# A change to a kernel

A Trainium2 kernel in Tile for eight cores. Each change is traced through the code before it is run; then its result is given, and at the end why.

## The inputs

From the reference program:

~~~python
D_MODEL = 2048
BATCH = 1
SEQ = 256
DEPTH = 2
N_MIXERS = 2
HGRN_EXPAND = 128
HGRN_HEADS = D_MODEL // HGRN_EXPAND
HGRN_F_DIM = HGRN_HEADS * HGRN_EXPAND
HGRN_I_DIM = D_MODEL
HGRN_HEAD_I = HGRN_I_DIM // HGRN_HEADS
CHUNK = 64
CONV_WIDTH = 3
D_FF = 5632
EPS = 1e-6
N_HGRN = (DEPTH + 1) // 2
N_SC = DEPTH // 2
kernel_name = "hgrn2_shortconv_interleaved_trunk"
_drawn_inputs = setup_float32
def setup_float32(seed: int = 0) -> dict:
    key = jax.random.key(0)
    ks = jax.random.split(key, 16)
    f32 = jnp.float32
    def w(k, shape, fan_in):
        return jax.random.normal(k, shape, f32) * (fan_in ** -0.5)
    def gain(k, shape):
        return 1.0 + 0.02 * jax.random.normal(k, shape, f32)
    return {
        "x": jax.random.normal(ks[0], (BATCH, SEQ, D_MODEL), f32),
        "norm_mix": gain(ks[1], (DEPTH, D_MODEL)),
        "norm_ffn": gain(ks[2], (DEPTH, D_MODEL)),
        "hgrn_w_in": w(ks[3], (N_HGRN, D_MODEL, 2 * HGRN_F_DIM + 2 * HGRN_I_DIM), D_MODEL),
        "hgrn_lb_table": 0.1 * jax.random.normal(ks[4], (DEPTH + 1, HGRN_F_DIM), f32),
        "hgrn_out_norm": gain(ks[5], (N_HGRN, HGRN_I_DIM)),
        "hgrn_w_out": w(ks[6], (N_HGRN, HGRN_I_DIM, D_MODEL), HGRN_I_DIM),
        "sc_w_in": w(ks[7], (N_SC, D_MODEL, 3 * D_MODEL), D_MODEL),
        "sc_conv": w(ks[8], (N_SC, CONV_WIDTH, D_MODEL), CONV_WIDTH),
        "sc_w_out": w(ks[9], (N_SC, D_MODEL, D_MODEL), D_MODEL),
        "ffn_w_up": w(ks[10], (DEPTH, D_MODEL, 2 * D_FF), D_MODEL),
        "ffn_conv": w(ks[11], (DEPTH, CONV_WIDTH, 2 * D_FF), CONV_WIDTH),
        "ffn_w_down": w(ks[12], (DEPTH, D_FF, D_MODEL), D_FF),
        "final_norm": gain(ks[13], (D_MODEL,)),
    }
def setup_float32(seed=0):
    import zlib
    import numpy as np
    out = dict(_drawn_inputs(seed))
    spreads = {}
    factors = {'hgrn_lb_table': 7.612, 'hgrn_out_norm': 3.49, 'final_norm': 7.726, 'norm_ffn': 5.137}
    for name, (base, spread) in spreads.items():
        noise = np.random.default_rng([zlib.crc32(name.encode()), seed]).standard_normal(out[name].shape)
        drawn = base * np.exp(spread * noise) if base else spread * noise
        out[name] = __import__('jax').numpy.asarray(drawn.astype(out[name].dtype))
    for name, factor in factors.items():
        out[name] = (out[name] * factor).astype(out[name].dtype)
    return out
def setup_inputs():
    return {k: jnp.asarray(v).astype(jnp.bfloat16) for k, v in setup_float32(0).items()}
~~~

## The kernel

This version passes the check below. Parts that the changes do not touch are left out, as marked.

~~~python
import numpy as np
import ml_dtypes
from concourse import bass, mybir
A = mybir.AluOpType
F = mybir.ActivationFunctionType
X = mybir.AxisListType.X
BF = mybir.dt.bfloat16
F32 = mybir.dt.float32
ALL = ("core_a", "core_b", "hbm")
LEVELS = (64, 32, 16, 8)
EPS = 1e-6
FMIN = 2.0e-9
WARM = 7
DEPTH_Q = 3
def input_shard_spec():
    return {
        "hgrn_lb_table": (None, ALL),
        "hgrn_out_norm": (None, ALL),
        "hgrn_w_out": (None, None, ALL),
        "sc_conv": (None, None, ALL),
        "sc_w_out": (None, None, ALL),
        "norm_ffn": (None, ALL),
        "final_norm": (ALL,),
        "ffn_w_down": (None, ALL, None),
    }
def _constants():
    t = np.arange(128)
    T, U = t[:, None], t[None, :]
    def pre(m):
        return ((T <= U) & (T // m == U // m)).astype(np.float32)
    def suf(m):
        return ((T > U) & (T // m == U // m)).astype(np.float32)
    cols, masks = [], []
    for m in LEVELS:
        right = t[(t // m) % 2 == 1]
        left = t[(t // m) % 2 == 0]
        cols += [pre(m)[:, right], suf(m)[:, left]]
        is_left = ((t // m) % 2 == 0)[:, None]
        masks.append((is_left & (T // (2 * m) == right[None, :] // (2 * m))).astype(np.float32))
    base = np.where((U % 8) >= 4, pre(4), -suf(4))
    cols += [base, pre(128), suf(128)]
    masks.append(((T // 8 == U // 8) & (T <= U)).astype(np.float32))
    c = np.concatenate(cols + masks, axis=1).astype(ml_dtypes.bfloat16)
    return np.eye(128, dtype=np.float32).astype(ml_dtypes.bfloat16), c
def kernel(tc, ins, outs):
    nc = tc.nc
    te, ve, se, ge, sy = nc.tensor, nc.vector, nc.scalar, nc.gpsimd, nc.sync
    ident_np, const_np = _constants()
    ident_d = nc.inline_tensor(ident_np, name="ident_const")
    const_d = nc.inline_tensor(const_np, name="hier_const")
    NCC = const_np.shape[1]
    with (
        tc.sbuf_pool(name="wp", bufs=1) as wp,
        tc.sbuf_pool(name="sb", bufs=1) as sb,
        tc.sbuf_pool(name="ov", bufs=1) as ov,
        tc.psum_pool(name="ps", bufs=1) as pp,
    ):
        def T(shape, dt, name, bufs=1):
            return sb.tile(shape, dt, name=name, tag=name, bufs=bufs)
        def W(shape, name, off):
            return wp.tile(shape, BF, name=name, offset=off)
        cursor = {"e": 0, "l": 0}
        late = {}
        def nbytes(shape, dt):
            n = 4 if dt == F32 else 2
            for d in shape[1:]:
                n *= d
            return (n + 31) // 32 * 32
        def E(shape, dt, name, alias=None):
            off = cursor["e"] if alias is None else late[alias][0]
            if alias is None:
                cursor["e"] += nbytes(shape, dt)
            late[name] = (off,)
            return ov.tile(shape, dt, name=name, offset=off)
        def L(shape, dt, name, bufs=1):
            b = nbytes(shape, dt)
            if ("L", name) not in late:
                late["L", name] = [cursor["l"], 0]
                cursor["l"] += b * bufs
            st = late["L", name]
            off = st[0] + (st[1] % bufs) * b
            st[1] += 1
            return ov.tile(shape, dt, name=f"{name}_{st[1]}", offset=off)
        def acc(name):
            return pp.tile([128, 512], F32, name=name, tag="acc", bufs=6)
        def sm(name, dt=F32):
            return pp.tile([128, 512 if dt == F32 else 1024], dt, name=name, tag="sm", bufs=2)
        recv = {}
        for h in range(2):
            recv["o", h] = T([128, 8, 258], BF, f"rv_o{h}")
            recv["h", h] = T([128, 8, 258], BF, f"rv_h{h}")
            recv["h2", h] = T([128, 8, 258], BF, f"rv_g{h}")
            recv["a2a", h] = T([128, 8, 256], BF, f"rv_a{h}")
        ident = T([128, 128], BF, "ident")
        ident32 = T([128, 128], F32, "ident32")
        cst = E([128, NCC], BF, "cst")
# ... lines 97 to 102 left out
        lv = T([128, 82], F32, "lv")
        hres = T([128, 2, 256], F32, "hres")
        queue = []
        def ld(dst, src):
            i = sy.dma_start(out=dst, in_=src)
            if len(queue) >= 22:
                tc.add_manual_dep(
                    i.ins, queue[-DEPTH_Q].ins.name,
                    mybir.DependencyInfo(mybir.DependencyClass.Sync, mybir.DependencyReason.DATA),
                    reason="keep the load queue short",
                )
            queue.append(i)
        groups = [list(range(8))]
        all_recv = [t[:] for t in recv.values()]
        with tc.manual_schedule(), tc.collective(replica_groups=groups, shared_outs=all_recv, sems=16) as cc:
            slot = [0]
            def send(dst, src, a2a=False):
                s = cc.sems[slot[0]]
                slot[0] += 1
                if a2a:
                    inc = cc.remote_dma_broadcast_einops(dst[:], src[:], remote_sem=s, rearrange="R p S f -> S p R f")
                else:
                    inc = cc.remote_dma_broadcast_einops(dst[:], src[:], remote_sem=s, repeat="R p f -> S p R f")
                cc.wait_inc(s, inc, acquire=[dst[:]])
            xin = E([128, 2, 2048], BF, "xin")
            for c in range(2):
# ... lines 129 to 148 left out
            ld(xo[:], ins["x"][0].rearrange("(h t) f -> t h f", t=128)[:, :, bass.ds(pid * 256, 256)])
            def rows(r0, n, src):
                ge.dma_start(out=lvr[r0:r0 + n, :], in_=src)
            def late_rows(part, gpid):
                if part == 0:
                    rows(0, 2, ins["hgrn_out_norm"][0, :].rearrange("(r p) -> r p", p=128))
# ... lines 155 to 187 left out
            for h in range(2):
                for b in range(4):
                    px = pp.tile([128, 4, 128], BF, name="px", tag="acc", bufs=6)
# ... lines 191 to 208 left out
            def rs_from(ss, name, width=1):
                ms = T([128, width], F32, name + "_ms", 2)
                ve.tensor_scalar(out=ms[:], in0=ss, scalar1=1.0 / 2048, scalar2=EPS, op0=A.mult, op1=A.add)
                r = T([128, width], F32, name + "_rs", 2)
                ge.tensor_tensor(out=r[:], in0=ms[:], in1=mhalf[:, 0:1].to_broadcast([128, width]), op=A.pow)
                return r
            def bcast_rs(col, dst):
                p = sm("pb")
                te.matmul(p[:, 0:128], col.to_broadcast([128, 128]), ident32[:], start=True, stop=True)
                se.activation(out=dst, in_=p[:, 0:128], func=F.Copy)
# ... lines 219 to 283 left out
            NB = 512
# ... lines 285 to 291 left out
            def decay(h):
# ... lines 293 to 311 left out
                else:
                    p2 = sm("psuf")
                    te.matmul(p2[:, 0:256], cst[:, NB + 256:NB + 384], hi[h][:], start=True, stop=False)
                    te.matmul(p2[:, 0:256], cst[:, NB + 256:NB + 384], lo[h][:], start=False, stop=True)
                    se.activation(out=ksuf[:], in_=p2[:, 0:256], func=F.Exp)
            decay(0)
            decay(1)
            pg = [acc("pg0"), acc("pg1")]
            def g_proj(h):
                for j in range(2):
                    for k in range(16):
                        te.matmul(pg[h][:, j * 128:(j + 1) * 128], wparts["g"][:, k, j * 128:(j + 1) * 128],
                                  xT[:, k, h * 128:(h + 1) * 128], start=k == 0, stop=k == 15)
            gr = E([128, 2, 256], F32, "gr", "sq_junk")
            sgg = E([128, 2, 256], BF, "sgg")
            def col(i):
                return lv[:, i:i + 1]
            MK = NB + 384
            qs = [E([128, 4, 2, 64], BF, f"qs{h}") for h in range(2)]
# ... lines 331 to 335 left out
            def mults(h):
                qh = qa[:, :, h * 128:(h + 1) * 128]
                for li, m in enumerate(LEVELS):
                    o = li * 128
                    ve.tensor_tensor(
                        out=qs[h][:, li].rearrange("p h (b m) -> p h b m", m=m),
                        in0=qh.rearrange("p h (b two m) -> p h b two m", two=2, m=m)[:, :, :, 1, :],
                        in1=elv[h][:, :, o:o + 64].rearrange("p h (b m) -> p h b m", m=m), op=A.mult)
                    ve.tensor_tensor(
                        out=ksz[h][:, li].rearrange("p h (b two m) -> p h b two m", two=2, m=m)[:, :, :, 0, :],
                        in0=kk[h][:].rearrange("p h (b two m) -> p h b two m", two=2, m=m)[:, :, :, 0, :],
                        in1=elv[h][:, :, o + 64:o + 128].rearrange("p h (b m) -> p h b m", m=m), op=A.mult)
                ve.tensor_tensor(out=qb[h][:], in0=qh, in1=eq[h][:], op=A.mult)
                ve.tensor_tensor(out=kb[h][:], in0=kk[h][:], in1=ek[h][:], op=A.mult)
                if h == 0:
                    ve.tensor_tensor(out=kw[:], in0=kT[0][:], in1=ksuf[:], op=A.mult)
                else:
                    ve.tensor_tensor(out=qpre[:], in0=qh, in1=epre[:], op=A.mult)
            def amat(h):
                for j in range(2):
                    pa = acc("pa")
                    for li in range(4):
                        te.matmul(pa[:, li * 64:(li + 1) * 64], ksz[h][:, li, j, :], qs[h][:, li, j, :], start=True, stop=True)
                    te.matmul(pa[:, 256:384], kb[h][:, j, :], qb[h][:, j, :], start=True, stop=True)
                    ve.tensor_tensor(out=at[h][:, j, :], in0=pa[:, 0:384], in1=cst[:, MK:MK + 384], op=A.mult)
                if h == 0:
                    pst = sm("pst")
                    for j in range(2):
                        te.matmul(pst[:, j * 128:(j + 1) * 128], kw[:, j * 128:(j + 1) * 128], va[0][:, j * 128:(j + 1) * 128], start=True, stop=True)
                    se.activation(out=sbf[:], in_=pst[:, 0:256].rearrange("p (j v) -> p j v", j=2), func=F.Copy)
            def msg_tile():
                return T([128, 258], BF, "msg", 4)
            def stat(sqt, msg):
                p = sm("pstat")
                for j in range(2):
                    te.matmul(p[:, j:j + 1], sqt[:, j, :], ones[:], start=True, stop=True)
                ve.tensor_copy(out=msg[:, 256:258], in_=p[:, 0:2])
            def omat(h):
                po = acc("po")
                for j in range(2):
                    v_ = va[h][:, j * 128:(j + 1) * 128]
                    oj = po[:, j * 128:(j + 1) * 128]
                    te.matmul(oj, v_, at[h][:, j, 256:384], start=True, stop=False)
                    if h == 1:
                        te.matmul(oj, sbf[:, j, :], qpre[:, j, :], start=False, stop=False)
                    for li, m in enumerate(LEVELS):
                        te.matmul(oj.rearrange("p (b two m) -> p b two m", two=2, m=m)[:, :, 1, :], v_,
                                  at[h][:, j, li * 64:(li + 1) * 64].rearrange("p (b m) -> p b m", m=m),
                                  start=False, stop=li == 3)
                msg = msg_tile()
                sqt = T([128, 2, 128], BF, "sqt", 2)
                pov = po[:, 0:256].rearrange("p (j t) -> p j t", j=2)
                se.activation(out=sqt[:], in_=pov, func=F.Square)
                for j in range(2):
                    ve.scalar_tensor_tensor(out=msg[:, j * 128:(j + 1) * 128], in0=po[:, j * 128:(j + 1) * 128],
                                            scalar=col(j), in1=sgg[:, j, h * 128:(h + 1) * 128], op0=A.mult, op1=A.mult)
                stat(sqt, msg)
                send(recv["o", h], msg)
            def gate(h):
                hs = slice(h * 128, (h + 1) * 128)
                ve.tensor_tensor(out=gr[:, :, hs], in0=pg[h][:, 0:256].rearrange("p (j t) -> p j t", j=2),
                                 in1=rsxB[:, hs].unsqueeze(1).to_broadcast([128, 2, 128]), op=A.mult)
                se.activation(out=sgg[:, :, hs], in_=gr[:, :, hs], func=F.Silu)
            g_proj(0)
            mults(0)
            amat(0)
            gate(0)
            g_proj(1)
            plv = sm("plv", BF)
            te.transpose(plv[:, 0:82], lvr[:, :], ident[0:82, 0:82])
            ve.tensor_copy(out=lv[:], in_=plv[:, 0:82])
            omat(0)
            mults(1)
            amat(1)
            gate(1)
            omat(1)
            us = L([128, 11, 258], F32, "us")
            wrem = L([128, 2048], BF, "wrem")
            act = [L([128, 6, 128], BF, f"act{h}") for h in range(2)]
            us2 = L([128, 2, 258], F32, "us2")
            def late_zeros():
                for h in range(2):
                    ge.memset(act[h][64:128, 5, :], 0.0)
                ge.memset(wrem[64:128, :], 0.0)
                ge.memset(us[:, :, 0:2], 0.0)
                ge.memset(us2[:, :, 0:2], 0.0)
            rsB = {}
            def recv_rs(key, h, want_sq=False):
                st = recv[key, h][:, :, 256:258]
                ss = T([128, 1], F32, "ss", 2)
                ve.tensor_reduce(out=ss[:], in_=st, axis=mybir.AxisListType.XY, op=A.add)
                return rs_from(ss[:], "rs")
            def bcast_new(r):
                t = T([128, 128], F32, "rsBt", 4)
                bcast_rs(r[:, 0:1], t[:])
                return t
            def push_h(h, c0, key):
                hv = hres[:, :, h * 128:(h + 1) * 128]
                sqt = T([128, 2, 128], BF, "sqt", 2)
                se.activation(out=sqt[:], in_=hv, func=F.Square)
                msg = msg_tile()
                for j in range(2):
                    ve.tensor_scalar(out=msg[:, j * 128:(j + 1) * 128], in0=hres[:, j, h * 128:(h + 1) * 128],
                                     scalar1=col(c0 + j), scalar2=None, op0=A.mult)
                def finish():
                    stat(sqt, msg)
                    send(recv[key, h], msg)
                return finish
            def out_proj(wt, key, h, hooks={}):
                p = acc("pout")
                for i in range(32):
                    j, k = divmod(i, 16)
                    if i in hooks:
                        hooks[i]()
                    te.matmul(p[:, j * 128:(j + 1) * 128], wt[:, k, j * 128:(j + 1) * 128],
                              recv[key, h][:, k // 2, (k % 2) * 128:(k % 2) * 128 + 128], start=k == 0, stop=k == 15)
                return p
            def load_up(l):
                wt = W([128, 16, 1472], f"w_up{l}", 47104)
                src = ins["ffn_w_up"][l].rearrange("(k p) n -> p k n", p=128)
                for c0, cn, kk_ in ((0, 256, 4), (256, 448, 2)):
                    for k0 in range(0, 16, kk_):
                        ld(wt[:, k0:k0 + kk_, c0:c0 + cn], src[:, k0:k0 + kk_, bass.ds(pid * 704 + c0, cn)])
                        ld(wt[:, k0:k0 + kk_, 768 + c0:768 + c0 + cn], src[:, k0:k0 + kk_, bass.ds(pid * 704 + 5632 + c0, cn)])
                return wt
            def load_down(l):
                wt = W([128, 5, 2048], f"w_dn{l}", 0)
                src = ins["ffn_w_down"][l]
                for k in range(5):
                    for c in range(2):
                        ld(wt[:, k, c * 1024:(c + 1) * 1024], src[k * 128:(k + 1) * 128, c * 1024:(c + 1) * 1024])
                ld(wrem[0:64, :], src[640:704, :])
                return wt
            def ffn_up_pair(l, wt, h, key, p, rbs):
                cb = 16 + 33 * l
                nb = 2 if p < 5 else 1
                ps = acc("pup")
                offs = (p * 128, 768 + p * 128) if p < 5 else (640,)
                r = recv_rs(key, h) if h not in rbs else None
                for b in range(nb):
                    for k in range(16):
                        te.matmul(ps[:, b * 128:(b + 1) * 128], wt[:, k, offs[b]:offs[b] + 128],
                                  recv[key, h][:, k // 2, (k % 2) * 128:(k % 2) * 128 + 128], start=k == 0, stop=k == 15)
                if r is not None:
                    rbs[h] = bcast_new(r)
                t0 = 2 + h * 128
                ve.tensor_tensor(out=us[:, 2 * p:2 * p + nb, t0:t0 + 128],
                                 in0=ps[:, 0:nb * 128].rearrange("p (b t) -> p b t", b=nb),
                                 in1=rbs[h][:].unsqueeze(1).to_broadcast([128, nb, 128]), op=A.mult)
                c = L([128, 2, 128], F32, "cv", 3)
                taps = []
                for b in range(nb):
                    ix = (cb + 15 * b + p, 5) if p < 5 else (cb + 30, 1)
                    taps.append([col(ix[0] + ix[1] * k) for k in range(3)])
                    se.activation(out=c[:, b, :], in_=us[:, 2 * p + b, t0:t0 + 128], func=F.Copy, scale=taps[b][2])
                def rest():
                    sg = L([128, 128], F32, "sg", 2)
                    rows_ = 128 if p < 5 else 64
                    for b in range(nb):
                        u = us[:, 2 * p + b, :]
                        for d in (1, 2):
                            ve.scalar_tensor_tensor(out=c[:, b, :], in0=u[:, t0 - d:t0 - d + 128], scalar=taps[b][2 - d],
                                                    in1=c[:, b, :], op0=A.mult, op1=A.add)
                        if b == 0:
                            se.activation(out=sg[0:rows_, :], in_=c[0:rows_, 0, :], func=F.Silu)
                    if p < 5:
                        val = c[:, 1, :]
                    else:
                        vr = L([64, 128], F32, "vr", 2)
                        se.activation(out=vr[:], in_=c[64:128, 0, :], func=F.Copy)
                        val = vr[:]
                    ve.tensor_tensor(out=act[h][0:rows_, p, :], in0=sg[0:rows_, :], in1=val, op=A.mult)
                return rest
            def ffn_down(wt, h):
                m = L([128, 8, 256], BF, "am", 2)
                for b in range(4):
                    ps = acc("pdn")
                    for jj in range(4):
                        j = 4 * b + jj
                        for k in range(6):
                            lw = wt[:, k, j * 128:(j + 1) * 128] if k < 5 else wrem[:, j * 128:(j + 1) * 128]
                            te.matmul(ps[:, jj * 128:(jj + 1) * 128], lw, act[h][:, k, :], start=k == 0, stop=k == 5)
                    dst = m[:, 2 * b:2 * b + 2, :]
                    src = ps[:].rearrange("p (s f) -> p s f", s=2)
                    if b % 2 == 0 and h == 1:
                        ve.tensor_copy(out=dst, in_=src)
                    else:
                        se.activation(out=dst, in_=src, func=F.Copy)
                    yield b
                send(recv["a2a", h], m, a2a=True)
            def reduce_a2a(h):
                eng = ge if h == 0 else ve
                r = recv["a2a", h]
                s1 = L([128, 4, 256], BF, "s1", 2)
                s2 = L([128, 2, 256], F32, "s2", 2)
                hv = hres[:, :, h * 128:(h + 1) * 128]
                eng.tensor_tensor(out=s1[:], in0=r[:, 0:4, :], in1=r[:, 4:8, :], op=A.add)
                eng.tensor_tensor(out=s2[:], in0=s1[:, 0:2, :], in1=s1[:, 2:4, :], op=A.add)
                for q in range(2):
                    eng.tensor_tensor(out=hv, in0=hv, in1=s2[:, q, :].rearrange("p (j t) -> p j t", j=2), op=A.add)
            def rem_copy(wt):
                ve.tensor_copy(out=wt[:, :, 704:768], in_=wt[:, :, 1408:1472])
            def add_mix(p, h, rb):
                pv_ = p[:, 0:256].rearrange("p (j t) -> p j t", j=2)
                hv = hres[:, :, h * 128:(h + 1) * 128]
                if rb is not None:
                    tmp = L([128, 2, 128], F32, "mixt", 2)
                    ve.tensor_tensor(out=tmp[:], in0=pv_, in1=rb[:].unsqueeze(1).to_broadcast([128, 2, 128]), op=A.mult)
                    pv_ = tmp[:]
                ve.tensor_tensor(out=hv, in0=hv, in1=pv_, op=A.add)
            wup0 = load_up(0)
            def mixer_out(wt, scaled, c0):
                fin = None
                for h in range(2):
                    r = recv_rs("o", h) if scaled else None
                    box = []
                    hooks = {}
                    if scaled:
                        hooks[20 if h == 0 else 16] = lambda r=r, box=box: box.append(bcast_new(r))
                    if fin is not None:
                        hooks[26] = fin
                    p = out_proj(wt, "o", h, hooks)
                    add_mix(p, h, box[0] if scaled else None)
                    fin = push_h(h, c0, "h")
                fin()
            pxo = sm("pxo", BF)
            for h in range(2):
                for j in range(2):
                    te.transpose(pxo[:, (h * 2 + j) * 128:(h * 2 + j + 1) * 128], xo[:, h, j * 128:(j + 1) * 128], ident[:])
            ve.tensor_copy(out=hres[:].rearrange("p j (h t) -> p h j t", h=2),
                           in_=pxo[:, 0:512].rearrange("p (h j t) -> p h j t", h=2, j=2))
            mixer_out(wout, True, 2)
            late_zeros()
            wdn0 = load_down(0)
            scw = W([128, 16, 768], "w_sc", 20480)
            ssrc = ins["sc_w_in"][0].rearrange("(k p) n -> p k n", p=128)
            for part in (1, 2, 0):
                for k0 in range(0, 16, 4):
                    ld(scw[:, k0:k0 + 4, part * 256:(part + 1) * 256], ssrc[:, k0:k0 + 4, bass.ds(pid * 256 + part * 2048, 256)])
            sco = W([128, 16, 256], "w_sco", 94208)
            for k0 in range(0, 16, 4):
                ld(sco[:, k0:k0 + 4, :], ins["sc_w_out"][0].rearrange("(k p) n -> p k n", p=128)[:, k0:k0 + 4, :])
            def ffn(l, wup, wdn, after_a, last):
                rbs = {}
                pend = []
                def up(h, p):
                    if (h, p) == (0, 2):
                        rem_copy(wup)
                    rest = ffn_up_pair(l, wup, h, "h", p, rbs)
                    flush()
                    pend.append(rest)
                def flush():
                    while pend:
                        pend.pop(0)()
                for p in range(6):
                    up(0, p)
                    if p == 3:
                        rbs[1] = bcast_new(recv_rs("h", 1))
                flush()
                up(1, 0)
                flush()
                for b in ffn_down(wdn, 0):
                    pass
                steps = after_a()
                for p in range(1, 6):
                    up(1, p)
                    if p >= 3:
                        next(steps, None)
                flush()
                for b in ffn_down(wdn, 1):
                    next(steps, None)
                for _ in steps:
                    pass
            def after_a0():
                yield
                reduce_a2a(0)
                fin = push_h(0, 6, "h2")
                yield
                fin()
                yield
            ffn(0, wup0, wdn0, after_a0, False)
            wup1 = load_up(1)
            wdn1 = load_down(1)
            def sc_in(h, key, hooks={}):
                r = recv_rs(key, h)
                rb2 = T([128, 128], F32, "rb2", 2)
                gcs = L([128, 2, 128], F32, "gcs", 2)
                c = L([128, 2, 128], F32, "cvs", 2)
                msg = msg_tile()
                ve.memset(msg[:, 256:258], 0.0)
                t0 = 2 + h * 128
                rb = None
                pa0, pa1, pb0, pb1 = acc("psc"), acc("psc"), acc("psc"), acc("psc")
                ps = {(1, 0): pa0[:, 0:128], (2, 0): pa0[:, 128:256], (1, 1): pa1[:, 0:128], (2, 1): pa1[:, 128:256],
                      (0, 0): pb0[:, 0:128], (0, 1): pb1[:, 0:128]}
                for part, j in ((1, 0), (2, 0), (1, 1), (2, 1), (0, 0), (0, 1)):
                    js = slice(j * 128, (j + 1) * 128)
                    if (part, j) in hooks:
                        hooks[part, j]()
                    for k in range(16):
                        te.matmul(ps[part, j], scw[:, k, part * 256 + j * 128:part * 256 + (j + 1) * 128],
                                  recv[key, h][:, k // 2, (k % 2) * 128:(k % 2) * 128 + 128], start=k == 0, stop=k == 15)
                    if part == 2 and rb is None:
                        rb = bcast_new(r)
                        ve.tensor_tensor(out=rb2[:], in0=rb[:], in1=rb[:], op=A.mult)
                    if part == 2:
                        u = us2[:, j, :]
                        w = [col(10 + 2 * k + j) for k in range(3)]
                        ve.tensor_tensor(out=gcs[:, j, :], in0=ps[1, j], in1=rb2[:], op=A.mult)
                        ve.tensor_tensor(out=u[:, t0:t0 + 128], in0=gcs[:, j, :], in1=ps[2, j], op=A.mult)
                        se.activation(out=c[:, j, :], in_=u[:, t0:t0 + 128], func=F.Copy, scale=w[2])
                        for d in (1, 2):
                            ve.scalar_tensor_tensor(out=c[:, j, :], in0=u[:, t0 - d:t0 - d + 128], scalar=w[2 - d],
                                                    in1=c[:, j, :], op0=A.mult, op1=A.add)
                        ve.tensor_tensor(out=c[:, j, :], in0=c[:, j, :], in1=rb[:], op=A.mult)
                    if part == 0:
                        ve.tensor_tensor(out=msg[:, js], in0=c[:, j, :], in1=ps[0, j], op=A.mult)
                send(recv["o", h], msg)
            box = []
            def red_b():
                reduce_a2a(1)
                box.append(push_h(1, 6, "h2"))
            sc_in(0, "h2", {(1, 1): red_b, (0, 1): lambda: box[0]()})
            sc_in(1, "h2")
            mixer_out(sco, False, 4)
            def final_push(h):
                hv = hres[:, :, h * 128:(h + 1) * 128]
                sqt = T([128, 2, 128], BF, "sqt", 2)
                se.activation(out=sqt[:], in_=hv, func=F.Square)
                fo = L([128, 2, 128], BF, "fo", 2)
                for j in range(2):
                    ve.tensor_scalar(out=fo[:, j, :], in0=hres[:, j, h * 128:(h + 1) * 128],
                                     scalar1=col(8 + j), scalar2=None, op0=A.mult)
                pt = sm("pt", BF)
                for j in range(2):
                    te.transpose(pt[:, j * 128:(j + 1) * 128], fo[:, j, :], ident[:])
                msg = msg_tile()
                ve.tensor_copy(out=msg[:, 0:256], in_=pt[:, 0:256])
                stat(sqt, msg)
                send(recv["h2", h], msg)
            def final_out(h):
                r = recv_rs("h2", h)
                ot = L([128, 8, 256], BF, "ot", 2)
                for q in range(4):
                    sl = slice(2 * q, 2 * q + 2)
                    src = recv["h2", h][:, sl, 0:256]
                    if q % 2 == 0:
                        ve.tensor_scalar(out=ot[:, sl, :], in0=src, scalar1=r[:, 0:1], scalar2=None, op0=A.mult)
                    else:
                        se.activation(out=ot[:, sl, :], in_=src, func=F.Copy, scale=r[:, 0:1])
                    eng = sy if q % 2 == 0 else se
                    eng.dma_start(out=outs[0][0, h * 128:(h + 1) * 128, q * 512:(q + 1) * 512],
                                  in_=ot[:, sl, :].rearrange("p r f -> p (r f)"))
            def after_a1():
                yield
                reduce_a2a(0)
                yield
                final_push(0)
                yield
                yield
                yield
                final_out(0)
                yield
            ffn(1, wup1, wdn1, after_a1, True)
            reduce_a2a(1)
            final_push(1)
            final_out(1)
~~~

## The check

Each version is built for the chip and then run in the instruction-level simulator with its race detector on. The run must end, and the outputs must be finite and agree with the reference within bounds. A version can fail by a data race, a semaphore race, a deadlock, NaN or inf, wrong values, a read of memory that it has not written, or a refusal by the build. The simulator fills memory that was never written with NaN and refuses most reads of bytes that still belong to an earlier tile. Tile gives a tile its slot at its first write; tiles of one tag take their slots in the order in which the code first writes them, while other ready work may be reordered; a deadlock over slots is found when the kernel is built.

## Change 1, to the kernel above

~~~diff
--- before.py
+++ after.py
@@ -11,7 +11,7 @@
 EPS = 1e-6
 FMIN = 2.0e-9
 WARM = 7
-DEPTH_Q = 3
+DEPTH_Q = 5
 def input_shard_spec():
     return {
         "hgrn_lb_table": (None, ALL),
@@ -405,6 +405,12 @@
             te.transpose(plv[:, 0:82], lvr[:, :], ident[0:82, 0:82])
             ve.tensor_copy(out=lv[:], in_=plv[:, 0:82])
             omat(0)
+            pxo = sm("pxo", BF)
+            for h in range(2):
+                for j in range(2):
+                    te.transpose(pxo[:, (h * 2 + j) * 128:(h * 2 + j + 1) * 128], xo[:, h, j * 128:(j + 1) * 128], ident[:])
+            se.activation(out=hres[:].rearrange("p j (h t) -> p h j t", h=2),
+                          in_=pxo[:, 0:512].rearrange("p (h j t) -> p h j t", h=2, j=2), func=F.Copy)
             mults(1)
             amat(1)
             gate(1)
@@ -453,7 +459,7 @@
             def load_up(l):
                 wt = W([128, 16, 1472], f"w_up{l}", 47104)
                 src = ins["ffn_w_up"][l].rearrange("(k p) n -> p k n", p=128)
-                for c0, cn, kk_ in ((0, 256, 4), (256, 448, 2)):
+                for c0, cn, kk_ in ((0, 256, 2), (256, 448, 1)):
                     for k0 in range(0, 16, kk_):
                         ld(wt[:, k0:k0 + kk_, c0:c0 + cn], src[:, k0:k0 + kk_, bass.ds(pid * 704 + c0, cn)])
                         ld(wt[:, k0:k0 + kk_, 768 + c0:768 + c0 + cn], src[:, k0:k0 + kk_, bass.ds(pid * 704 + 5632 + c0, cn)])
@@ -462,67 +468,101 @@
                 wt = W([128, 5, 2048], f"w_dn{l}", 0)
                 src = ins["ffn_w_down"][l]
                 for k in range(5):
-                    for c in range(2):
-                        ld(wt[:, k, c * 1024:(c + 1) * 1024], src[k * 128:(k + 1) * 128, c * 1024:(c + 1) * 1024])
-                ld(wrem[0:64, :], src[640:704, :])
+                    for c in range(4):
+                        ld(wt[:, k, c * 512:(c + 1) * 512], src[k * 128:(k + 1) * 128, c * 512:(c + 1) * 512])
+                for c in range(2):
+                    ld(wrem[0:64, c * 1024:(c + 1) * 1024], src[640:704, c * 1024:(c + 1) * 1024])
                 return wt
-            def ffn_up_pair(l, wt, h, key, p, rbs):
+            def ffn_up_pair(l, wt, h, key, p, rbs, split=False, flush=None):
                 cb = 16 + 33 * l
                 nb = 2 if p < 5 else 1
-                ps = acc("pup")
                 offs = (p * 128, 768 + p * 128) if p < 5 else (640,)
                 r = recv_rs(key, h) if h not in rbs else None
-                for b in range(nb):
+                t0 = 2 + h * 128
+                c = L([128, 2, 128], F32, "cv", 3)
+                ix = [(cb + 15 * b + p, 5) if p < 5 else (cb + 30, 1) for b in range(nb)]
+                taps = [[col(i0 + st * k) for k in range(3)] for i0, st in ix]
+                rows_ = 128 if p < 5 else 64
+                sg = []
+                def mms(dst, b):
                     for k in range(16):
-                        te.matmul(ps[:, b * 128:(b + 1) * 128], wt[:, k, offs[b]:offs[b] + 128],
+                        te.matmul(dst, wt[:, k, offs[b]:offs[b] + 128],
                                   recv[key, h][:, k // 2, (k % 2) * 128:(k % 2) * 128 + 128], start=k == 0, stop=k == 15)
-                if r is not None:
-                    rbs[h] = bcast_new(r)
-                t0 = 2 + h * 128
-                ve.tensor_tensor(out=us[:, 2 * p:2 * p + nb, t0:t0 + 128],
-                                 in0=ps[:, 0:nb * 128].rearrange("p (b t) -> p b t", b=nb),
-                                 in1=rbs[h][:].unsqueeze(1).to_broadcast([128, nb, 128]), op=A.mult)
-                c = L([128, 2, 128], F32, "cv", 3)
-                taps = []
-                for b in range(nb):
-                    ix = (cb + 15 * b + p, 5) if p < 5 else (cb + 30, 1)
-                    taps.append([col(ix[0] + ix[1] * k) for k in range(3)])
-                    se.activation(out=c[:, b, :], in_=us[:, 2 * p + b, t0:t0 + 128], func=F.Copy, scale=taps[b][2])
-                def rest():
-                    sg = L([128, 128], F32, "sg", 2)
-                    rows_ = 128 if p < 5 else 64
-                    for b in range(nb):
-                        u = us[:, 2 * p + b, :]
-                        for d in (1, 2):
-                            ve.scalar_tensor_tensor(out=c[:, b, :], in0=u[:, t0 - d:t0 - d + 128], scalar=taps[b][2 - d],
-                                                    in1=c[:, b, :], op0=A.mult, op1=A.add)
-                        if b == 0:
-                            se.activation(out=sg[0:rows_, :], in_=c[0:rows_, 0, :], func=F.Silu)
+                def conv(b, first=True):
+                    u = us[:, 2 * p + b, :]
+                    for d in (0, 1, 2) if first else (1, 2):
+                        src = u[:, t0 - d:t0 - d + 128]
+                        if d == 0:
+                            ve.tensor_scalar(out=c[:, b, :], in0=src, scalar1=taps[b][2], scalar2=None, op0=A.mult)
+                        else:
+                            ve.scalar_tensor_tensor(out=c[:, b, :], in0=src, scalar=taps[b][2 - d], in1=c[:, b, :], op0=A.mult, op1=A.add)
+                    if b == 0:
+                        sg.append(L([128, 128], F32, "sg", 2))
+                        se.activation(out=sg[0][0:rows_, :], in_=c[0:rows_, 0, :], func=F.Silu)
+                def product():
                     if p < 5:
                         val = c[:, 1, :]
                     else:
                         vr = L([64, 128], F32, "vr", 2)
                         se.activation(out=vr[:], in_=c[64:128, 0, :], func=F.Copy)
                         val = vr[:]
-                    ve.tensor_tensor(out=act[h][0:rows_, p, :], in0=sg[0:rows_, :], in1=val, op=A.mult)
+                    ve.tensor_tensor(out=act[h][0:rows_, p, :], in0=sg[0][0:rows_, :], in1=val, op=A.mult)
+                if split:
+                    for b in range(nb):
+                        ps = acc("pup")
+                        mms(ps[:, 0:128], b)
+                        ve.tensor_tensor(out=us[:, 2 * p + b, t0:t0 + 128], in0=ps[:, 0:128], in1=rbs[h][:], op=A.mult)
+                        if b == 0:
+                            flush()
+                        conv(b)
+                    product()
+                    return None
+                ps = acc("pup")
+                for b in range(nb):
+                    mms(ps[:, b * 128:(b + 1) * 128], b)
+                if r is not None:
+                    rbs[h] = bcast_new(r)
+                ve.tensor_tensor(out=us[:, 2 * p:2 * p + nb, t0:t0 + 128],
+                                 in0=ps[:, 0:nb * 128].rearrange("p (b t) -> p b t", b=nb),
+                                 in1=rbs[h][:].unsqueeze(1).to_broadcast([128, nb, 128]), op=A.mult)
+                for b in range(nb):
+                    se.activation(out=c[:, b, :], in_=us[:, 2 * p + b, t0:t0 + 128], func=F.Copy, scale=taps[b][2])
+                def rest():
+                    for b in range(nb):
+                        conv(b, False)
+                    product()
                 return rest
-            def ffn_down(wt, h):
+            def ffn_down(wt, h, stagger=False):
                 m = L([128, 8, 256], BF, "am", 2)
+                korder = (0, 1, 2, 5, 3, 4)
+                banks = [acc("pdn") for _ in range(4)]
+                def mm(b, jj, k):
+                    j = 4 * b + jj
+                    lw = wt[:, k, j * 128:(j + 1) * 128] if k < 5 else wrem[:, j * 128:(j + 1) * 128]
+                    te.matmul(banks[b][:, jj * 128:(jj + 1) * 128], lw, act[h][:, k, :], start=k == 0, stop=k == 4)
+                if stagger:
+                    for ks in (korder[:5], korder[5:]):
+                        for b in range(4):
+                            for k in ks:
+                                mm(b, 0, k)
                 for b in range(4):
-                    ps = acc("pdn")
-                    for jj in range(4):
-                        j = 4 * b + jj
-                        for k in range(6):
-                            lw = wt[:, k, j * 128:(j + 1) * 128] if k < 5 else wrem[:, j * 128:(j + 1) * 128]
-                            te.matmul(ps[:, jj * 128:(jj + 1) * 128], lw, act[h][:, k, :], start=k == 0, stop=k == 5)
+                    for jj in range(1 if stagger else 0, 4):
+                        for k in korder:
+                            mm(b, jj, k)
                     dst = m[:, 2 * b:2 * b + 2, :]
-                    src = ps[:].rearrange("p (s f) -> p s f", s=2)
+                    src = banks[b][:].rearrange("p (s f) -> p s f", s=2)
                     if b % 2 == 0 and h == 1:
                         ve.tensor_copy(out=dst, in_=src)
                     else:
                         se.activation(out=dst, in_=src, func=F.Copy)
                     yield b
                 send(recv["a2a", h], m, a2a=True)
+            def reduce_pe(h):
+                p = acc("pred")
+                for q in range(8):
+                    te.matmul(p[:, 0:256], ident[:], recv["a2a", h][:, q, :], start=q == 0, stop=q == 7)
+                hv = hres[:, :, h * 128:(h + 1) * 128]
+                ve.tensor_tensor(out=hv, in0=hv, in1=p[:, 0:256].rearrange("p (j t) -> p j t", j=2), op=A.add)
             def reduce_a2a(h):
                 eng = ge if h == 0 else ve
                 r = recv["a2a", h]
@@ -546,72 +586,67 @@
             wup0 = load_up(0)
             def mixer_out(wt, scaled, c0):
                 fin = None
+                r = [recv_rs("o", 0) if scaled else None, None]
                 for h in range(2):
-                    r = recv_rs("o", h) if scaled else None
                     box = []
                     hooks = {}
                     if scaled:
-                        hooks[20 if h == 0 else 16] = lambda r=r, box=box: box.append(bcast_new(r))
+                        hooks[20 if h == 0 else 16] = lambda h=h, box=box: box.append(bcast_new(r[h]))
                     if fin is not None:
                         hooks[26] = fin
                     p = out_proj(wt, "o", h, hooks)
+                    if scaled and h == 0:
+                        r[1] = recv_rs("o", 1)
                     add_mix(p, h, box[0] if scaled else None)
                     fin = push_h(h, c0, "h")
                 fin()
-            pxo = sm("pxo", BF)
-            for h in range(2):
-                for j in range(2):
-                    te.transpose(pxo[:, (h * 2 + j) * 128:(h * 2 + j + 1) * 128], xo[:, h, j * 128:(j + 1) * 128], ident[:])
-            ve.tensor_copy(out=hres[:].rearrange("p j (h t) -> p h j t", h=2),
-                           in_=pxo[:, 0:512].rearrange("p (h j t) -> p h j t", h=2, j=2))
             mixer_out(wout, True, 2)
             late_zeros()
             wdn0 = load_down(0)
             scw = W([128, 16, 768], "w_sc", 20480)
             ssrc = ins["sc_w_in"][0].rearrange("(k p) n -> p k n", p=128)
             for part in (1, 2, 0):
-                for k0 in range(0, 16, 4):
-                    ld(scw[:, k0:k0 + 4, part * 256:(part + 1) * 256], ssrc[:, k0:k0 + 4, bass.ds(pid * 256 + part * 2048, 256)])
+                for k0 in range(0, 16, 2):
+                    ld(scw[:, k0:k0 + 2, part * 256:(part + 1) * 256], ssrc[:, k0:k0 + 2, bass.ds(pid * 256 + part * 2048, 256)])
             sco = W([128, 16, 256], "w_sco", 94208)
-            for k0 in range(0, 16, 4):
-                ld(sco[:, k0:k0 + 4, :], ins["sc_w_out"][0].rearrange("(k p) n -> p k n", p=128)[:, k0:k0 + 4, :])
+            for k0 in range(0, 16, 2):
+                ld(sco[:, k0:k0 + 2, :], ins["sc_w_out"][0].rearrange("(k p) n -> p k n", p=128)[:, k0:k0 + 2, :])
             def ffn(l, wup, wdn, after_a, last):
                 rbs = {}
                 pend = []
-                def up(h, p):
+                def up(h, p, split=False):
                     if (h, p) == (0, 2):
                         rem_copy(wup)
-                    rest = ffn_up_pair(l, wup, h, "h", p, rbs)
+                    rest = ffn_up_pair(l, wup, h, "h", p, rbs, split, flush)
                     flush()
-                    pend.append(rest)
+                    if rest is not None:
+                        pend.append(rest)
                 def flush():
                     while pend:
                         pend.pop(0)()
-                for p in range(6):
+                up(0, 0)
+                r1 = recv_rs("h", 1)
+                for p in (1, 2, 5, 3):
                     up(0, p)
-                    if p == 3:
-                        rbs[1] = bcast_new(recv_rs("h", 1))
+                    if p == 5:
+                        rbs[1] = bcast_new(r1)
+                up(0, 4)
                 flush()
                 up(1, 0)
                 flush()
                 for b in ffn_down(wdn, 0):
                     pass
+                reduce_a2a(0)
                 steps = after_a()
-                for p in range(1, 6):
+                for p in (1, 2, 5, 3):
                     up(1, p)
-                    if p >= 3:
-                        next(steps, None)
-                flush()
-                for b in ffn_down(wdn, 1):
+                up(1, 4, True)
+                for b in ffn_down(wdn, 1, True):
                     next(steps, None)
                 for _ in steps:
                     pass
             def after_a0():
-                yield
-                reduce_a2a(0)
-                fin = push_h(0, 6, "h2")
-                yield
-                fin()
+                push_h(0, 6, "h2")()
                 yield
             ffn(0, wup0, wdn0, after_a0, False)
             wup1 = load_up(1)
@@ -638,6 +673,8 @@
                     if part == 2 and rb is None:
                         rb = bcast_new(r)
                         ve.tensor_tensor(out=rb2[:], in0=rb[:], in1=rb[:], op=A.mult)
+                        if "post20" in hooks:
+                            hooks["post20"]()
                     if part == 2:
                         u = us2[:, j, :]
                         w = [col(10 + 2 * k + j) for k in range(3)]
@@ -653,9 +690,9 @@
                 send(recv["o", h], msg)
             box = []
             def red_b():
-                reduce_a2a(1)
+                reduce_pe(1)
                 box.append(push_h(1, 6, "h2"))
-            sc_in(0, "h2", {(1, 1): red_b, (0, 1): lambda: box[0]()})
+            sc_in(0, "h2", {"post20": red_b, (0, 0): lambda: box[0]()})
             sc_in(1, "h2")
             mixer_out(sco, False, 4)
             def final_push(h):
@@ -687,16 +724,12 @@
                     eng.dma_start(out=outs[0][0, h * 128:(h + 1) * 128, q * 512:(q + 1) * 512],
                                   in_=ot[:, sl, :].rearrange("p r f -> p (r f)"))
             def after_a1():
-                yield
-                reduce_a2a(0)
-                yield
                 final_push(0)
-                yield
                 yield
                 yield
                 final_out(0)
                 yield
             ffn(1, wup1, wdn1, after_a1, True)
-            reduce_a2a(1)
+            reduce_pe(1)
             final_push(1)
             final_out(1)
~~~

### Trace

1. The diff, in its order.
   - `DEPTH_Q` goes from 3 to 5 (the load-queue dependency distance).
   - The `pxo` block moves up, between `omat(0)` and `mults(1)`; its copy into `hres` moves from VectorE to ScalarE. Tag `sm`.
   - `load_up`, `load_down`, `scw` and `sco` loads are cut into smaller pieces.
   - `ffn_up_pair` gets `split`, `flush`, `conv`, `product`. Buffers `cv`, `sg`, `vr`, `us`, `act`; tag `acc`.
   - `ffn_down` gets `korder`, four `banks` up front, and `stagger`.
   - `reduce_pe` is new: identity matmuls into an `acc` bank.
   - `mixer_out` takes `r[1]` earlier. `ffn` orders p as 0,1,2,5,3,4, takes `r1` early, and runs `reduce_a2a(0)` itself.
   - `after_a0`, `after_a1`, the `sc_in` hooks and the tail follow suit.

2. Load queue. `queue[-DEPTH_Q]` is read only when `len(queue) >= 22`, so index -5 exists, and each load waits on an earlier one only. No cycle can come from that. Coverage of `load_up`: `(0,256,2)` gives k0=0,2,…,14; `(256,448,1)` gives k0=0..15; columns 0..703 and 768..1471 as before. `load_down`: c=0..3 covers 0..2047; `wrem` columns 0..1023 and 1024..2047. `scw` and `sco` steps of 2 reach 16. Each piece still has 128 (or 64) partitions in its slowest dimension, and runs of 448 or 512 elements; descriptors are few. Every byte read later is still written.

3. `pxo` moved. Are its inputs written? `ld(xo[:], ...)` and `ident` come before; the lines that fill `ident` are left out, but `plv` already transposes with it just above. `hres` is one T tile with no earlier printed writer, and `add_mix` is its next user. `se.activation(out=hres..., in_=pxo[:, 0:512]...)` reads bf16 PSUM and writes fp32 SBUF; the Trainium skill's PSUM page allows ScalarE reads of any element-aligned dtype. Tag `sm` has two slots: `plv`, `pstat`, `pxo` in first-write order, each evacuated by an instruction that needs no later PE work. There is no cycle.

4. `ffn_up_pair`, plain path. For p=0, h=0: `r` is taken, 32 matmuls run, `rbs[0]` is set, `us[:,0:2,2:130]` is written, ScalarE writes `c` with tap 2. `rest` runs `conv(b, False)`, so d=1,2 only, and tap 2 is not added twice. The conditional in `for d in (0, 1, 2) if first else (1, 2)` selects the whole tuple. `sg` is appended at b=0 before `product` reads `sg[0]`. For p=5, `ix` is `(cb + 30, 1)`, the old value; `rows_`=64 and `vr` is partitions 0..63, matching `sg[0:64]`.

5. Split path, p=4, h=1. b=0: bank `pup`, product with `rbs[1]`, then `flush()` emits the rest of p=3, then `conv(0)` with d=0,1,2 and Silu. b=1: second bank, `conv(1)`, then `product` writes `act[1][:,4,:]`. `ve.tensor_scalar` with a `[P,1]` fp32 scalar and `scalar2=None` has the same form as in `push_h`. `rbs[1]` is set at h=0, p=5, well before. `None` is not appended to `pend`. The reads `u[:, t0-d:...]` with t0=130 touch columns 128,129, written at h=0 for the same p.

6. New p order. Does p=5 read columns 704..767 of `wup` unwritten? `rem_copy(wup)` is emitted at `(0, 2)`, and 5 comes after 2, so they are filled. Rotation of `cv` (3 slots): slot of trip n is reused at trip n+3, while its last reader is emitted in trip n+1. `sg` has 2 slots, each read by `product` before the next `sg` is written. The sequence of first `L` calls stays `mixt`, `cv`, `sg`, `vr`, `am`, `s1`, `s2`, so the offsets over the E region do not move.

7. `ffn_down`. Start is k=0, first in `korder`; stop is k=4, last. Without stagger: bank b, jj=0..3, six matmuls each. With stagger: jj=0 gets k=0,1,2,5,3 in banks 0,1,2,3, then k=4 in each bank. Does a start clear the bits of an open group? The PSUM page says `first_mm` clears the whole 2 KiB bank in the written quadrants. The only open group in bank b is jj=0, and it receives k=4 before any jj=1 start in that bank; other banks are untouched. Each of 16 columns blocks gets six products; jj=0 is skipped in the second loop, so nothing is added twice.
   Slots: two `pup` and four `pdn` make six, the tag's `bufs`. First writes go 0,1,2,3, and the `pup` banks are released by VectorE, which needs only matmuls emitted earlier. Evacuation of bank b overlaps writes to bank b+1, which is another bank.
   `act[1]` k=5 is flushed at `up(1,3)`, k=3 and k=4 inside the split, before `ffn_down(wdn, 1, True)`.

8. `reduce_pe`. `te.matmul(p[:, 0:256], ident[:], recv["a2a", h][:, q, :], ...)`: bf16 by bf16, 256 columns, eight terms; start at q=0. The sum covers the same eight slots as `reduce_a2a`, in fp32, and lands on the same `(j t)` view of `hres`. One PSUM input in the add. The operands are legal.

9. Early receive reads. `r[1] = recv_rs("o", 1)` blocks VectorE until the message of `omat(1)` has arrived, and that send is emitted before `mixer_out`. `r1 = recv_rs("h", 1)` waits on `fin()` of `mixer_out`, also earlier on every core. `ss`, `rs_ms`, `rs_rs` have two slots: `r` is consumed in `up(0, 0)` before `r1` is taken, and `r1` is consumed at p=5 before another `recv_rs`. In `mixer_out`, `r[0]` is consumed at hook 20 before `r[1]` exists.

10. Reduction placement. `reduce_a2a(0)` follows the exhausted `ffn_down(wdn, 0)`, so its send is emitted. `after_a0` then runs `push_h(0, 6, "h2")()` at the first yield of `ffn_down(1)`: `hres` h=0 is already summed in program order. PE waits there on `sqt`, ScalarE on GpSimd, GpSimd on the a2a(0) of all cores; every core has sent that earlier. In `after_a1` the trips give `final_push(0)`, nothing, `final_out(0)`, end; `next(steps, None)` tolerates exhaustion. The wait for `h2`,0 at b=2 needs sends of b=0 only.

11. `sc_in(0)` hooks. "post20" runs once, at (2,0), when `rb` was None. `acc` use: `pa0`, `pred`, `pa1`, `pb0`, `pb1`, five of six. PE stands at `pred` for a2a(1), sent at the end of `ffn_down(1)`. `box[0]()` at (0,0) follows `red_b`, so `box` is not empty. `msg` has four slots and two are live.

12. Cross-core reuse of `recv`. Can a peer's second a2a(1) overtake this core's `reduce_pe(1)` reads? Those reads feed `hres`, then the `h2`,1 message, which each peer needs in `sc_in(1)`, long before its next a2a(1). For `recv["h",1]`, `r1` feeds `rbs[1]`, hence `act[1]` and a2a(1), which peers need before `mixer_out` sends `h` again. `recv["o",1]`: `r[1]` feeds the h,1 message likewise. Sends still number 16: eight up to `h2` of ffn 0 and eight after, against `sems=16`, with one slot each.

13. Weighing. The internals of `decay` and `late_rows` are partly left out and no changed line depends on them beyond names already used. No fault was found. The riskiest new access is the staggered accumulation with groups open in four banks; it is closed by the `korder[5:]` pass finishing each jj=0 group before `range(1, 4)` starts a new one in that bank. The forecast is that the version passes.

Verdict before the run: it passes the check (chance of passing: 90 in 100).

### Result

The version passed the check.

## Why change 1 passed

A near version read memory that it had not written, or went out of bounds:

~~~text
concourse.bass_interp.WorkerFailure: Worker process crashed during simulation: 1 (exit code 1), 2 (exit code 1), 3 (exit code 1), 4 (exit code 1), 5 (exit code 1), 6 (exit code 1), 8 (exit code 1)
Worker 1 raised RuntimeError: Attempt to read data for sbuf tensor hres_124 (id: 24) accessed memory that's uninitialized
(The other workers' errors are in this exception's `raised`, and on stderr.)
~~~

From that version to this one:

~~~diff
--- before.py
+++ after.py
@@ -406,4 +406,10 @@
             ve.tensor_copy(out=lv[:], in_=plv[:, 0:82])
             omat(0)
+            pxo = sm("pxo", BF)
+            for h in range(2):
+                for j in range(2):
+                    te.transpose(pxo[:, (h * 2 + j) * 128:(h * 2 + j + 1) * 128], xo[:, h, j * 128:(j + 1) * 128], ident[:])
+            se.activation(out=hres[:].rearrange("p j (h t) -> p h j t", h=2),
+                          in_=pxo[:, 0:512].rearrange("p (h j t) -> p h j t", h=2, j=2), func=F.Copy)
             mults(1)
             amat(1)
~~~

The change moves the `pxo` block. The old copy stood just before `mixer_out(wout, True, 2)`; the new one stands after `omat(0)`, as `se.activation(out=hres[:].rearrange(...), in_=pxo[:, 0:512]..., func=F.Copy)`. It is the only printed line that fills `hres` rather than updating it. Its four transposes fill `pxo[:, 0:512]`, and the copy covers both j, both h and all 128 columns, so the whole tile is written before the first `add_mix`, which does `ve.tensor_tensor(out=hv, in0=hv, in1=pv_, op=A.add)`.

The near version lacks exactly these lines. No printed line there gives `hres` its first value; the rest only update it in place. The message names `hres_124` as uninitialized. The reader is likely that add in `add_mix` for h=0, the first printed access to `hres`; the message gives no instruction.

The rule comes from the check and the message: a VectorE read of an SBUF tile never written is refused. A move is a deletion plus an insertion, and only the insertion keeps the initial value.

The other large risk is the staggered `ffn_down`. The PSUM page says a `first_mm` matmul clears the bits of its whole bank in the quadrants written. Each bank's jj=0 group gets its sixth product in the `korder[5:]` pass, before jj=1 starts there.

On a chip. No chip run of this version is shown, and a pass in the simulator leaves that open.

The trace in hindsight. The forecast was right. Step 3 decided it: it names the moved copy and `add_mix` as the next user of `hres`. Step 13 instead ranked the staggered accumulation as riskiest, although the near version fails on `hres`.

Step 6 is false: "The sequence of first `L` calls stays `mixt`, `cv`, `sg`, `vr`, `am`, `s1`, `s2`". It omits `us`, `wrem`, `act0`, `act1` and `us2`, which come first, and `gcs`, `cvs`, `fo` and `ot`, which come after; these and the listed order are unchanged, so its conclusion holds for each name's base offset.

Step 2 is false where it says that the pieces have "runs of 448 or 512 elements": the first column block of `load_up` and the `scw` and `sco` pieces have runs of 256, and the `wrem` pieces have runs of 1024. The coverage it counts is right.

Step 3 leaves the loading of `ident` to left-out lines. The pass settles, for the simulator, the slot, receive-reuse and load-queue doubts of steps 2, 7 and 12.

To carry over. When a block that gives an accumulated tile its first value is moved, check that the inserted copy really stands, covers the whole tile, and comes before the first in-place add.
